# A change to a kernel

A Trainium2 kernel in Tile for eight cores. Each change is traced through the code before it is run; then its result is given, and at the end why.

## The inputs

From the reference program:

~~~python
D_MODEL = 1024
BATCH = 1
SEQ = 1024
DEPTH = 1
CHUNK = 64
N_META = 16
N_SB_HEADS = 8
SB_HEAD_DIM = 64
SB_WIDTH = N_SB_HEADS * SB_HEAD_DIM
CONV_CHANNELS = 512
CONV_KERNEL = 31
MIX_WIDTH = SB_WIDTH + CONV_CHANNELS
IN_COLS = 3 * SB_WIDTH + 2 * CONV_CHANNELS
D_FF = ((8 * D_MODEL // 3 + 255) // 256) * 256
QUERY_BLOCK = 128
EPS = 1e-6
kernel_name = "hybrid_stickbreak_conformer_conv_block"
_drawn_inputs = setup_float32
def setup_float32(seed: int = 0) -> dict:
    key = jax.random.key(0)
    ks = jax.random.split(key, 16)
    f32 = jnp.float32
    nrm = lambda k, shape, s: jax.random.normal(k, shape, f32) * s
    return {
        "x": jax.random.normal(ks[0], (BATCH, SEQ, D_MODEL), f32),
        "meta_tokens": nrm(ks[1], (N_META, D_MODEL), 1.0),
        "mix_norm_g": 1.0 + nrm(ks[2], (DEPTH, D_MODEL), 0.02),
        "w_in": nrm(ks[3], (DEPTH, D_MODEL, IN_COLS), D_MODEL ** -0.5),
        "conv_dw_w": nrm(ks[4], (DEPTH, CONV_KERNEL, CONV_CHANNELS), CONV_KERNEL ** -0.5),
        "conv_dw_b": nrm(ks[5], (DEPTH, CONV_CHANNELS), 0.02),
        "conv_ln_g": 1.0 + nrm(ks[6], (DEPTH, CONV_CHANNELS), 0.02),
        "conv_ln_b": nrm(ks[7], (DEPTH, CONV_CHANNELS), 0.02),
        "w_out": nrm(ks[8], (DEPTH, MIX_WIDTH, D_MODEL), MIX_WIDTH ** -0.5),
        "ffn_norm_g": 1.0 + nrm(ks[9], (DEPTH, D_MODEL), 0.02),
        "w_gate": nrm(ks[10], (DEPTH, D_MODEL, D_FF), D_MODEL ** -0.5),
        "w_up": nrm(ks[11], (DEPTH, D_MODEL, D_FF), D_MODEL ** -0.5),
        "w_down": nrm(ks[12], (DEPTH, D_FF, D_MODEL), D_FF ** -0.5),
        "final_norm_g": 1.0 + nrm(ks[13], (D_MODEL,), 0.02),
    }
def setup_float32(seed=0):
    import zlib
    import numpy as np
    out = dict(_drawn_inputs(seed))
    spreads = {}
    factors = {'mix_norm_g': 4.137,
     'conv_dw_b': 3.813,
     'conv_ln_g': 15.863,
     'conv_ln_b': 36.056,
     'ffn_norm_g': 4.37,
     'final_norm_g': 20.543}
    for name, (base, spread) in spreads.items():
        noise = np.random.default_rng([zlib.crc32(name.encode()), seed]).standard_normal(out[name].shape)
        drawn = base * np.exp(spread * noise) if base else spread * noise
        out[name] = __import__('jax').numpy.asarray(drawn.astype(out[name].dtype))
    for name, factor in factors.items():
        out[name] = (out[name] * factor).astype(out[name].dtype)
    return out
def setup_inputs():
    return {k: jnp.asarray(v).astype(jnp.bfloat16) for k, v in setup_float32(0).items()}
~~~

## The kernel

This version passes the check below.

~~~python
import concourse.bass as bass
import concourse.tile as tile
from concourse import mybir
from concourse.kernels.custom_comms.mesh import tile_mesh_alltoall_device
from concourse.libnrt import PhysicalAddress, get_dma_mask_from_physical
from concourse.replica_groups import logical_to_physical_core_id
BF = mybir.dt.bfloat16
F32 = mybir.dt.float32
AF = mybir.ActivationFunctionType
OP = mybir.AluOpType
GROUPS = [list(range(8))]
EPS = 1e-6
D = 1024
KT = 8
NT = 1040
FF = 2816
NEG = -1.0e30
def input_shard_spec():
    ax = ("core_a", "core_b", "hbm")
    return {
        "x": (None, ax, None),
        "conv_dw_w": (None, None, ax),
        "conv_dw_b": (None, ax),
    }
def kernel(tc, ins, outs):
    nc = tc.nc
    out = outs[0]
    x = ins["x"][0]
    meta = ins["meta_tokens"]
    SZ = 190 * 1024
    with tc.sbuf_pool(name="s", bufs=1) as sp, tc.psum_pool(name="ps", bufs=1) as psum:
        WG, WU, WD, WO = 0, 45056, 90112, 135168
        R2 = WO + 16384
        class Region:
            def __init__(self, base, end):
                self.at, self.end = base, end
            def size(self, shape, dt):
                n = 1
                for k in shape[1:]:
                    n *= k
                n *= 4 if dt == F32 else 2
                return -(-n // 32) * 32
            def tile(self, shape, dt, name):
                n = self.size(shape, dt)
                t = sp.tile(shape, dt, name=name, offset=self.at, bufs=1)
                self.at += n
                assert self.at <= self.end, (name, self.at)
                return t
            def later(self, shape, dt, name):
                at = self.at
                self.at += self.size(shape, dt)
                assert self.at <= self.end, (name, self.at)
                return lambda: sp.tile(shape, dt, name=name, offset=at, bufs=1)
            def ring(self, shape, dt, name, bufs):
                n = self.size(shape, dt)
                base = self.at
                self.at += n * bufs
                assert self.at <= self.end, (name, self.at)
                cnt = [0]
                def get():
                    i = cnt[0]
                    cnt[0] += 1
                    return sp.tile(shape, dt, name=f"{name}_{i}", offset=base + (i % bufs) * n)
                return get
        C = Region(R2, SZ)
        xown = C.tile([128, D], BF, "xown")
        ident = C.tile([128, 128], BF, "ident")
        ones = C.tile([128, 128], BF, "ones")
        mhalf = C.tile([128, 1], F32, "mhalf")
        scr = C.tile([128, 2], F32, "scr")
        gf = C.tile([128, 8], F32, "gf")
        lngf = C.tile([128, 4], F32, "lngf")
        lnbf = C.tile([128, 4], F32, "lnbf")
        glb = C.tile([128, D], BF, "glb")
        apk = C.tile([128, 4, 128], BF, "apk")
        cmx = C.tile([128, 4, 128], BF, "cmx")
        R3 = C.at
        B = Region(R3, SZ)
        A = Region(WD, WD + 45056)
        hm = [B.tile([128, 2, 128], BF, f"hm{i}") for i in range(4)]
        hall = [B.tile([128, 2, NT], BF, f"hall{i}") for i in range(4)]
        win = B.tile([128, KT, 5, 64], BF, "win")
        MT = B.at
        mt = B.tile([16, D], BF, "mt")
        mxs = B.tile([16, D], BF, "mxs")
        f32ring = B.ring([128, 512], F32, "f32", 4)
        print("proj end", B.at, SZ, flush=True)
        junk = sp.tile([128, D], BF, name="junk", offset=WD + 36000)
        xs = sp.tile([128, D], BF, name="xs", offset=WD + 38048)
        qT = A.tile([128, D], BF, "qT")
        kT = A.tile([128, NT], BF, "kT")
        tri = A.tile([128, 128], BF, "tri")
        hmeta = A.tile([128, KT, 16], BF, "hmeta")
        nones = A.tile([128, 128], BF, "nones")
        nident = A.tile([128, 128], BF, "nident")
        mask = A.tile([128, 128], BF, "mask")
        mask8 = A.tile([128, 16], BF, "mask8")
        vsb = A.tile([128, 9, 64], BF, "vsb")
        mgs = A.tile([128, 16], F32, "mgs")
        mtg = A.tile([64, 16], F32, "mtg")
        U = A.tile([128, 15 + NT // 2], BF, "U")
        sw = A.tile([128, 16, 2, 64], BF, "sw")
        i2 = A.tile([128, 64], BF, "i2")
        dw = A.tile([31, 2, 64], BF, "dw")
        gm = A.tile([128, KT], BF, "gm")
        gmr = A.tile([KT, 128], BF, "gmr")
        cr = A.tile([16, 128], BF, "cr")
        w2 = A.tile([128, 32], BF, "w2")
        dwb = A.tile([128, 1], BF, "dwb")
        dwbf = A.tile([128, 1], F32, "dwbf")
        sm = A.tile([128, 8], F32, "sm")
        sm2 = A.tile([128, 8], F32, "sm2")
        st6 = A.tile([128, 6], F32, "st6")
        mv = A.tile([128, 4], F32, "mv")
        apay = A.tile([128, 8, 64], BF, "apay")
        arecv = A.tile([128, 8, 64], BF, "arecv")
        cn = A.tile([128, 512], BF, "cn")
        make_SP = A.later([128, 5120], BF, "SP")
        make_LB = A.later([128, 4736 + 8 * 112], BF, "LB")
        make_C = A.later([128, 3680], BF, "C")
        print("att end", A.at, WD + 45056, flush=True)
        wo = sp.tile([128, KT, D], BF, name="wo", offset=WO)
        wg = sp.tile([128, KT, FF], BF, name="wg", offset=WG)
        wu = sp.tile([128, KT, FF], BF, name="wu", offset=WU)
        chunks = [(i * 512, min(512, FF - i * 512)) for i in range(6)]
        ET = mybir.EngineType
        region = tc.manual_schedule()
        region.__enter__()
        if True:
            uses = {}
            def bank(name, shape, dt, *banks):
                k = uses.get(banks, 0)
                uses[banks] = k + 1
                return psum.tile(shape, dt, name=f"{name}_{banks[0]}_{k}", offset=2048 * banks[k % len(banks)])
            qk = [bank("qk", [128, 512], F32, g) for g in range(2)]
            ccp = [bank("cc", [128, 512], F32, 2 + g) for g in range(2)]
            def rstd(dst, tmp, src, n):
                nc.gpsimd.tensor_scalar(tmp, src, EPS, None, op0=OP.add)
                nc.gpsimd.tensor_tensor(out=dst, in0=tmp, in1=mhalf[:n], op=OP.pow)
            wos = ins["w_out"][0].rearrange("(kt p) n -> p kt n", p=128)
            wgs = ins["w_gate"][0].rearrange("(kt p) n -> p kt n", p=128)
            wus = ins["w_up"][0].rearrange("(kt p) n -> p kt n", p=128)
            wlist = []
            for kt in (4, 5, 6, 7, 0, 1, 2, 3):
                wlist.append((wo[:, kt], wos[:, kt], wo[:, kt, 0:1]))
            for (o, n) in chunks:
                for dst, src in ((wg, wgs), (wu, wus)):
                    step = 4 if n < 512 else 1 if o < 1536 else 2
                    for k in range(0, KT, step):
                        wlist.append((dst[:, k : k + step, o : o + n], src[:, k : k + step, o : o + n], dst[:, k, o : o + 1]))
            wpos = [0]
            def weights(upto):
                for d, s, _ in wlist[wpos[0] : upto]:
                    nc.sync.dma_start(out=d, in_=s)
                wpos[0] = max(wpos[0], upto)
            def hold(src, copy):
                g = wlist[wpos[0]][2]
                copy(g[0 : src.shape[0]], src)
            with tc.collective(replica_groups=GROUPS, shared_outs=[h[:] for h in hall], sems=4) as cc:
                nc.sync.dma_start(out=xown[:], in_=x[:, :])
                nc.scalar.dma_start(out=mt[:], in_=meta[:, :])
                nc.scalar.dma_start(out=gmr[:], in_=ins["mix_norm_g"][0].rearrange("(kt p) -> kt p", p=128))
                pid = nc.sync.partition_id()
                win_src = ins["w_in"][0].rearrange("(kt p) (f e) -> p kt f e", p=128, f=5)
                def load_win(f):
                    nc.sync.dma_start(out=win[:, :, f], in_=win_src[:, :, f, bass.ds(pid * 64, 64)])
                for f in (0, 1, 3, 4):
                    load_win(f)
                nc.sync.dma_start(out=cr[0:4], in_=ins["conv_ln_g"][0].rearrange("(j p) -> j p", p=128))
                nc.sync.dma_start(out=cr[4:8], in_=ins["conv_ln_b"][0].rearrange("(j p) -> j p", p=128))
                nc.sync.dma_start(out=cr[8:16], in_=ins["ffn_norm_g"][0].rearrange("(kt p) -> kt p", p=128))
                nc.vector.memset(apay[:], 0.0)
                nc.vector.memset(scr[:], 0.0)
                nc.vector.memset(mhalf[:], -0.5)
                nc.vector.memset(ones[:], 1.0)
                nc.vector.memset(nones[:], -1.0)
                nc.vector.memset(mask[:], 0.0)
                nc.vector.memset(w2[:], 0.0)
                nc.vector.memset(U[:, 0:15], 0.0)
                nc.vector.memset(qT[64:128], 0.0)
                nc.vector.memset(kT[64:128], 0.0)
                nc.vector.memset(mask8[:], 0.0)
                nc.scalar.activation(scr[:, 1:2], scr[:, 0:1], AF.Tanh)
                nc.gpsimd.memset(ident[:], 1.0)
                nc.gpsimd.affine_select(ident[:], ident[:], pattern=[[1, 128]], compare_op=OP.is_equal, fill=0.0, base=0, channel_multiplier=-1)
                for k in range(2):
                    nc.gpsimd.dma_start(out=dw[:, k], in_=ins["conv_dw_w"][0])
                dwb_src = ins["conv_dw_b"][0].rearrange("(c o) -> c o", o=1)
                nc.gpsimd.dma_start(out=dwb[0:64], in_=dwb_src, allow_slow_non_contiguous=True)
                nc.scalar.activation(junk[:, 0:576], xown[:, 0:576], AF.Square, scale=1.0 / 32.0, accum_out=sm[:, 0:1])
                nc.vector.scalar_tensor_tensor(junk[:, 576:1024], in0=xown[:, 576:1024], scalar=1.0 / 1024.0, in1=xown[:, 576:1024], op0=OP.mult, op1=OP.mult, accum_out=sm[:, 3:4])
                nc.vector.scalar_tensor_tensor(sm[:, 1:2], in0=sm[:, 0:1], scalar=EPS, in1=sm[:, 3:4], op0=OP.add, op1=OP.add)
                nc.gpsimd.tensor_tensor(out=sm[:, 2:3], in0=sm[:, 1:2], in1=mhalf[:], op=OP.pow)
                nc.scalar.activation(mxs[:], mt[:], AF.Square, scale=1.0 / 32.0, accum_out=sm2[:16, 0:1])
                rstd(sm2[:16, 2:3], sm2[:16, 1:2], sm2[:16, 0:1], 16)
                warm = bank("warm", [128, 512], F32, 4)
                def warmup(n):
                    for _ in range(n):
                        nc.tensor.matmul(warm[:], lhsT=apay[:, 0:2].rearrange("p a b -> p (a b)"), rhs=apay[:].rearrange("p a b -> p (a b)"), start=True, stop=True)
                warmup(7)
                gmp = bank("gmp", [128, KT], BF, 5)
                nc.tensor.transpose(gmp[:], gmr[:], ident[0:KT, 0:KT])
                nc.vector.tensor_copy(gm[:], gmp[:])
                warmup(2)
                for q in range(4):
                    s = slice(q * 256, q * 256 + 256)
                    nc.vector.tensor_scalar(xs[:, s], xown[:, s], sm[:, 2:3], None, op0=OP.mult)
                for q in range(4):
                    hp = bank("hp", [128, 2, 128], BF, 6, 7)
                    for k in range(2):
                        kt = q * 2 + k
                        nc.tensor.transpose(hp[:, k], xs[:, kt * 128 : (kt + 1) * 128], ident[:])
                    nc.vector.tensor_tensor(out=hm[q][:], in0=hp[:], in1=gm[:, 2 * q : 2 * q + 2].unsqueeze(2).broadcast_to([128, 2, 128]), op=OP.mult)
                if True:
                    for q in range(4):
                        cc.remote_dma_broadcast_einops(hall[q][:, :, 16:NT], hm[q][:], remote_sem=cc.sems[q], repeat="R p k t -> S p k (R t)")
                    nc.vector.tensor_copy(win[:, 0, 2, 0:1], hm[3][:, 0, 0:1])
                    load_win(2)
                    nc.sync.dma_start(out=dwb[64:128], in_=dwb_src, allow_slow_non_contiguous=True)
                    weights(32)
                    warmup(6)
                    nc.scalar.mul(mxs[:], mt[:], sm2[:16, 2:3])
                    mp = bank("mp", [128, KT, 16], BF, 5)
                    for kt in range(KT):
                        nc.tensor.transpose(mp[:, kt], mxs[:, kt * 128 : (kt + 1) * 128], ident[:16, :16])
                    wt = bank("wt", [128, 32], BF, 4)
                    crp = bank("crp", [128, 16], BF, 7)
                    nc.tensor.transpose(crp[:], cr[:], ident[0:16, 0:16])
                    nc.tensor.transpose(wt[:, 0:31], dw[:].rearrange("j a c -> j (a c)"), ident[0:31, 0:31])
                    nc.vector.tensor_tensor(out=hmeta[:], in0=mp[:], in1=gm[:].unsqueeze(2).broadcast_to([128, KT, 16]), op=OP.mult)
                    nc.vector.tensor_scalar(lngf[:], crp[:, 0:4], 0.5, None, op0=OP.mult)
                    nc.vector.tensor_scalar(lnbf[:], crp[:, 4:8], 0.5, None, op0=OP.mult)
                    nc.vector.tensor_copy(gf[:], crp[:, 8:16])
                    nc.vector.tensor_copy(i2[0:64], ident[0:64, 0:64])
                    nc.vector.tensor_copy(i2[64:128], ident[64:128, 64:128])
                    nc.vector.tensor_scalar(w2[0:64, 1:32], wt[0:64, 0:31], 0.5, None, op0=OP.mult)
                    nc.vector.tensor_scalar(w2[64:128, 0:31], wt[64:128, 0:31], 0.5, None, op0=OP.mult)
                    nc.gpsimd.affine_select(mask[:], mask[:], pattern=[[1, 128]], compare_op=OP.is_gt, fill=NEG, base=0, channel_multiplier=-1)
                    nc.gpsimd.tensor_scalar(nident[:], ident[:], -1.0, None, op0=OP.mult)
                    nc.gpsimd.memset(tri[:], -1.0)
                    nc.gpsimd.affine_select(tri[:], tri[:], pattern=[[-1, 128]], compare_op=OP.is_gt, fill=0.0, base=0, channel_multiplier=1)
                    nc.gpsimd.affine_select(mask8[:], mask8[:], pattern=[[0, 16]], compare_op=OP.is_ge, fill=NEG, base=-112, channel_multiplier=1)
                    nc.gpsimd.affine_select(mask8[:], mask8[:], pattern=[[1, 16]], compare_op=OP.is_gt, fill=NEG, base=112, channel_multiplier=-1)
                    for p2 in range(2):
                        st = 1 - p2
                        w2v = w2[:].rearrange("p (d two) -> p d two", two=2)[:, :, st : st + 1]
                        nc.gpsimd.tensor_tensor(
                            out=sw[:, :, p2, :],
                            in0=i2[:].unsqueeze(1).broadcast_to([128, 16, 64]),
                            in1=w2v.broadcast_to([128, 16, 64]),
                            op=OP.mult,
                        )
                    for q in range(4):
                        cc.wait_inc(cc.sems[q], 16, acquire=[hall[q][:]])
            for q in range(4):
                nc.vector.tensor_copy(hall[q][:, :, 0:16], hmeta[:, 2 * q : 2 * q + 2])
            def hpos(kt, lo, n):
                return hall[kt // 2][:, kt % 2, lo : lo + n]
            def wcol(kt, f):
                return win[:, kt, f : f + 2].rearrange("p a b -> p (a b)")
            def mm(out_, kt, f, rhs):
                nc.tensor.matmul(out_, lhsT=wcol(kt, f), rhs=rhs, start=kt == 0, stop=kt == KT - 1)
            def gate(g, a, t, n, s0):
                nc.scalar.activation(t, g, AF.Tanh, scale=0.5)
                def mul():
                    for p in range(2):
                        nc.vector.scalar_tensor_tensor(
                            U[p * 64 : (p + 1) * 64, 15 + s0 : 15 + s0 + n // 2],
                            in0=t.rearrange("c (s two) -> c s two", two=2)[:, :, p],
                            scalar=1.0,
                            in1=a.rearrange("c (s two) -> c s two", two=2)[:, :, p],
                            op0=OP.add,
                            op1=OP.mult,
                        )
                return mul
            def project_conv(g, lo, hi):
                for kt in range(lo, hi):
                    mm(ccp[g][:], kt, 3, hpos(kt, 16 + 512 * g, 512))
            def project_qk(lo, hi):
                for g in (1, 0):
                    for kt in range(lo, hi):
                        mm(qk[g][:], kt, 0, hpos(kt, 16 + 512 * g, 512))
            mq = bank("mq", [128, 3, 64], F32, 5)
            for q in range(4):
                for g in range(2):
                    if q == 3:
                        project_conv(g, 2 * q, 2 * q + 2)
                project_qk(2 * q, 2 * q + 2)
                if q == 0:
                    for kt in range(KT):
                        mm(mq[:, 0, 0:16], kt, 0, hmeta[:, kt])
                    for kt in range(KT):
                        mm(mq[:, 2, 0:16], kt, 3, hmeta[:, kt])
                for g in range(2):
                    if q < 3:
                        project_conv(g, 2 * q, 2 * q + 2)
            nc.vector.tensor_copy(kT[0:64, 0:16], mq[64:128, 0, 0:16])
            nc.vector.tensor_copy(mgs[:], mq[:, 2, 0:16])
            mul_m = gate(mgs[64:128], mgs[0:64], mtg[:], 16, 0)
            t0_, t1_ = f32ring(), f32ring()
            mul_0 = gate(ccp[0][64:128], ccp[0][0:64], t0_[0:64], 512, 8)
            mul_1 = gate(ccp[1][64:128], ccp[1][0:64], t1_[0:64], 512, 264)
            mul_m()
            vp = bank("vp", [128, 8, 64], F32, 7)
            def project_v(r):
                d = vp[:, r] if r < 8 else vq[:]
                for kt in range(KT):
                    nc.tensor.matmul(d, lhsT=hpos(kt, min(128 * r, NT - 128), 128), rhs=win[:, kt, 2], start=kt == 0, stop=kt == KT - 1)
            nc.scalar.copy(qT[0:64, 512:1024], qk[1][0:64])
            nc.scalar.activation(scr[:, 1:2], scr[:, 0:1], AF.Softplus)
            nc.vector.tensor_copy(kT[0:64, 528:1040], qk[1][64:128])
            nc.vector.tensor_copy(kT[0:64, 16:528], qk[0][64:128])
            mul_0()
            mul_1()
            vq = bank("vq", [128, 64], F32, 3)
            nc.gpsimd.tensor_copy(dwbf[:], dwb[:])
            cpay = sp.tile([64, 8, 128], BF, name="cpay", offset=MT)
            crecv = sp.tile([64, 8, 128], BF, name="crecv", offset=MT + 2048)
            SP, LB, CC = make_SP(), make_LB(), make_C()
            groups = [[(1, 8), (1, 7), (1, 6)], [(1, 5)], [(1, 4)], [(1, 3)], [(1, 2)], [(1, 1)], [(1, 0)], [(0, 4), (0, 3), (0, 2)], [(0, 1)], [(0, 0)]]
            def first(h, m):
                return max(128 * m - 16, 512 * h)
            where = {}
            at = 0
            for b, members in enumerate(groups):
                o = 0
                for h, m in members:
                    n = 512 * h + 512 - first(h, m)
                    pad = 112 if first(h, m) == 128 * m - 16 else 0
                    if pad:
                        nc.gpsimd.memset(LB[:, at : at + pad], 0.0)
                    where[h, m] = (b, o, n, at + pad)
                    o += n
                    at += pad + n
            def piece(m):
                b, o, n, _ = where[m]
                return SP[:, b * 512 + o : b * 512 + o + n]
            def lb(m):
                _, _, n, at = where[m]
                return LB[:, at : at + n]
            later = {}
            at = 0
            for h in (1, 0):
                top = 4 * h + 4
                later[h, top] = piece((h, top))
                for m in range(top - 1, 0, -1):
                    n = where[h, m][2]
                    later[h, m] = CC[:, at : at + n]
                    at += n
            on_act = (3, 4, 5, 6)
            def scores(b):
                z = bank("z", [128, 512], F32, 4, 5, 6)
                ops = []
                for h, m in groups[b]:
                    _, o, n, _ = where[h, m]
                    f = first(h, m)
                    k0 = min(128 * m, NT - 128)
                    ops.append((z[:, o : o + n], kT[:, k0 : k0 + 128], qT[:, f : f + n]))
                    skip = f - (128 * m - 16)
                    if skip < 128:
                        e = min(128 - skip, n)
                        ops.append((z[:, o : o + e], ident[:], mask8[:] if m == 8 else mask[:, skip : skip + e]))
                for k, (d, l, r) in enumerate(ops):
                    nc.tensor.matmul(d, lhsT=l, rhs=r, start=k == 0, stop=k == len(ops) - 1)
                w = sum(where[m][2] for m in groups[b])
                if b in on_act:
                    (m,) = groups[b]
                    nc.scalar.activation(piece(m), z[:], AF.Softplus, scale=0.125)
                    nc.scalar.activation(lb(m), z[:], AF.Softplus, scale=-0.125)
                    return
                s32 = f32ring()
                nc.scalar.activation(s32[:, :w], z[:, :w], AF.Softplus, scale=0.125)
                if b == 0:
                    nc.scalar.copy(qT[0:64, 0:512], qk[0][0:64])
                nc.gpsimd.tensor_copy(SP[:, 512 * b : 512 * b + w], s32[:, :w])
                for m in groups[b]:
                    _, o, n, _ = where[m]
                    nc.vector.scalar_tensor_tensor(lb(m), in0=z[:, o : o + n], scalar=0.125, in1=s32[:, o : o + n], op0=OP.mult, op1=OP.subtract)
                for h, m in groups[b]:
                    _, o, n, _ = where[h, m]
                    if (h, m + 1) in where and m and n > where[h, m + 1][2]:
                        e = n - where[h, m + 1][2]
                        nc.gpsimd.tensor_copy(later[h, m][:, :e], s32[:, o : o + e])
            def add_later(h, m):
                n, n1 = where[h, m][2], where[h, m + 1][2]
                nc.vector.tensor_tensor(out=later[h, m][:, n - n1 : n], in0=piece((h, m))[:, n - n1 : n], in1=later[h, m + 1], op=OP.add)
            on_dve = (4, 5, 6)
            def weigh(b):
                p = bank("p", [128, 512], F32, 0, 1, 5, 6, 4)
                ops = []
                for h, m in groups[b]:
                    _, o, n, _ = where[h, m]
                    d = p[:, o : o + n]
                    ops.append((d, tri[:], piece((h, m))))
                    if b not in on_dve:
                        ops.append((d, nident[:] if b in on_act else ident[:], lb((h, m))))
                    if (h, m + 1) in later:
                        n1 = where[h, m + 1][2]
                        ops.append((p[:, o + n - n1 : o + n], nones[:], later[h, m + 1]))
                for k, (d, l, r) in enumerate(ops):
                    nc.tensor.matmul(d, lhsT=l, rhs=r, start=k == 0, stop=k == len(ops) - 1)
                if b in on_dve:
                    (m,) = groups[b]
                    t = f32ring()
                    nc.vector.tensor_tensor(out=t[:], in0=p[:], in1=lb(m), op=OP.subtract if b in on_act else OP.add)
                    nc.scalar.activation(lb(m), t[:], AF.Exp)
                    return
                for m in groups[b]:
                    _, o, n, _ = where[m]
                    nc.scalar.activation(lb(m), p[:, o : o + n], AF.Exp)
            def values(av, i):
                h = i // 4
                for m in range(i + 2):
                    c = where[h, m][3] - first(h, m) + 128 * i
                    nc.tensor.matmul(av, lhsT=LB[:, c : c + 128], rhs=vsb[:, m], start=m == 0, stop=m == i + 1)
            def conv(cv, lo, hi):
                for d in range(lo, hi):
                    nc.tensor.matmul(cv[:], lhsT=sw[:, d].rearrange("p a b -> p (a b)"), rhs=U[:, d + 8 : d + 8 + 512], start=d == 0, stop=d == 15)
            def conv_send(cv):
                for p in range(2):
                    nc.scalar.activation(
                        cpay[:].rearrange("c r (s two) -> c (r s) two", two=2)[:, :, p],
                        cv[p * 64 : (p + 1) * 64],
                        AF.Identity,
                        bias=dwbf[p * 64 : (p + 1) * 64],
                    )
                weights(50)
                tile_mesh_alltoall_device(tc, crecv[:], cpay[:], replica_groups=GROUPS)
            def conv_norm():
                ct = bank("ct", [128, 512], BF, 3)
                for c in range(8):
                    nc.tensor.transpose(ct[:, c * 64 : (c + 1) * 64], crecv[:, c], ident[0:64, 0:64])
                nc.vector.bn_stats(st6[:], ct[:])
                nc.vector.bn_aggr(mv[:, 0:2], st6[:])
                rstd(mv[:, 3:4], mv[:, 2:3], mv[:, 1:2], 128)
                return ct
            def conv_affine(ct):
                nc.vector.scalar_tensor_tensor(mv[:, 2:3], in0=mv[:, 0:1], scalar=-1.0, in1=mv[:, 3:4], op0=OP.mult, op1=OP.mult)
                nc.vector.tensor_scalar(cn[:], ct[:], mv[:, 3:4], mv[:, 2:3], op0=OP.mult, op1=OP.add)
            def conv_back():
                ctb = bank("ctb", [128, 4, 128], BF, 2)
                for j in range(4):
                    nc.tensor.transpose(ctb[:, j], cn[:, j * 128 : (j + 1) * 128], ident[:])
                return ctb
            def conv_silu(ctb):
                y, th = f32ring(), f32ring()
                for j in range(4):
                    nc.vector.tensor_scalar(y[:, j * 128 : (j + 1) * 128], ctb[:, j], lngf[:, j : j + 1], lnbf[:, j : j + 1], op0=OP.mult, op1=OP.add)
                nc.scalar.activation(th[:], y[:], AF.Tanh)
                def last():
                    nc.vector.scalar_tensor_tensor(cmx[:].rearrange("p a b -> p (a b)"), in0=th[:], scalar=1.0, in1=y[:], op0=OP.add, op1=OP.mult)
                return last
            def out_residual(m):
                nc.tensor.matmul(ho[m // 4][:, m % 4], lhsT=xown[:, m * 128 : (m + 1) * 128], rhs=ident[:], start=m % 4 == 0, stop=False)
            def out_conv(m):
                hm = ho[m // 4][:, m % 4]
                cs = slice(m * 128, (m + 1) * 128)
                for j in range(4):
                    nc.tensor.matmul(hm, lhsT=wo[:, 4 + j, cs], rhs=cmx[:, j], start=False, stop=False)
            cv = bank("cv", [128, 512], F32, 2)
            cv = bank("cv", [128, 512], F32, 2)
            fills = [lambda r=r: project_v(r) for r in range(5)]
            fills += [lambda d=d: conv(cv, d, d + 1) for d in range(16)]
            fills += [lambda r=r: project_v(r) for r in range(5, 9)]
            def fill(n):
                for _ in range(n):
                    if fills:
                        fills.pop(0)()
            adds = {0: [(1, 7), (1, 6)], 1: [(1, 5)], 2: [(1, 4)], 3: [(1, 3)], 4: [(1, 2)], 5: [(1, 1)], 7: [(0, 3), (0, 2)], 8: [(0, 1)]}
            fill(4)
            prev = None
            for b, n in ((0, 1), (1, 0), (2, 3), (3, 4), (4, 4), (5, 5), (6, 1), (7, 1), (8, 1), (9, 1)):
                scores(b)
                for h, j in adds.get(prev, ()):
                    add_later(h, j)
                prev = b
                fill(n)
                if b == 7:
                    conv_send(cv)
            nc.scalar.activation(scr[:, 1:2], scr[:, 0:1], AF.Exp)
            nc.vector.tensor_copy(vsb[:, 0:8], vp[:])
            nc.vector.tensor_copy(vsb[:, 8], vq[:])
            for b in (0, 1, 2, 3, 4):
                weigh(b)
            ct = conv_norm()
            weigh(5)
            conv_affine(ct)
            for b in (6, 7):
                weigh(b)
            ctb = conv_back()
            weigh(8)
            silu_last = conv_silu(ctb)
            silu_last()
            weigh(9)
            nc.scalar.activation(scr[:, 1:2], scr[:, 0:1], AF.Silu)
            for h, pb in ((1, 7), (0, 3)):
                av = bank("av", [128, 4, 64], F32, pb)
                for i in range(4 * h + 3, 4 * h - 1, -1):
                    values(av[:, i - 4 * h], i)
                nc.vector.tensor_copy(apay[:, 4 * h : 4 * h + 4], av[:])
            hold(apay[:, 0, 0:1], nc.vector.tensor_copy)
            tile_mesh_alltoall_device(tc, arecv[:], apay[:], replica_groups=GROUPS)
            ho = [bank("ho", [128, 4, 128], F32, 5 + i) for i in range(2)]
            for m in range(8):
                out_residual(m)
            for m in range(4):
                out_conv(m)
            ap = bank("ap", [128, 4, 128], BF, 0)
            for j in range(4):
                nc.tensor.transpose(ap[:, j], arecv[:, 2 * j : 2 * j + 2].rearrange("p a b -> p (a b)"), ident[:])
            nc.vector.tensor_copy(apk[:], ap[:])
            for m in range(4, 8):
                out_conv(m)
            weights(len(wlist))
            F = Region(R3, SZ)
            hT = F.tile([128, 8, 128], BF, "hT")
            hTr = F.tile([128, 8, 128], BF, "hTr")
            sq = F.tile([128, 8, 128], BF, "sq")
            aT = F.tile([128, 22, 128], BF, "aT")
            oL = F.tile([128, 512], BF, "oL")
            oR = F.tile([128, 512], BF, "oR")
            t0 = F.tile([128, 768], F32, "t0")
            junk2 = F.tile([128, 512], BF, "junk2")
            ms = F.tile([128, 4], F32, "ms")
            ms3 = F.tile([128, 6], F32, "ms3")
            rs = F.tile([128, 128], F32, "rs")
            re = F.tile([128, 128], F32, "re")
            idf = F.tile([128, 128], F32, "idf")
            gr = F.ring([128, 4, 128], F32, "gs", 2)
            slr = F.ring([128, 4, 128], F32, "sl", 2)
            ur = F.ring([128, 4, 128], F32, "us", 2)
            for m in range(8):
                hm = ho[m // 4][:, m % 4]
                for j in range(4):
                    nc.tensor.matmul(hm, lhsT=wo[:, j, m * 128 : (m + 1) * 128], rhs=apk[:, j], start=False, stop=j == 3 and m % 4 == 3)
                if m % 4 == 3:
                    nc.vector.tensor_tensor(out=hT[:, m - 3 : m + 1], in0=ho[m // 4][:], in1=gf[:, m - 3 : m + 1].unsqueeze(2).broadcast_to([128, 4, 128]), op=OP.mult)
                    nc.scalar.activation(sq[:, m - 3 : m + 1], ho[m // 4][:], AF.Square, scale=1.0 / 32.0)
                    nc.scalar.copy(hTr[:, m - 3 : m + 1], ho[m // 4][:])
        if True:
            wd = sp.tile([128, 22, D], BF, name="wd", offset=WD)
            wds = ins["w_down"][0].rearrange("(f p) n -> p f n", p=128)
            nc.sync.dma_start(out=glb[:], in_=ins["final_norm_g"].rearrange("(o n) -> o n", o=1).broadcast_to([128, D]))
            quarters = [(0, 512, 2), (512, 256, 4), (768, 256, 4)]
            for o, n, step in quarters:
                for f in range(0, 22, step):
                    e = min(22, f + step)
                    nc.sync.dma_start(out=wd[:, f:e, o : o + n], in_=wds[:, f:e, o : o + n])
            def up(ci):
                o, n = chunks[ci]
                nf = n // 128
                g = bank("g", [128, 4, 128], F32, 2, 3)
                u = bank("u", [128, 4, 128], F32, 0, 1)
                for kt in range(KT):
                    for f in range(nf):
                        nc.tensor.matmul(g[:, f], lhsT=wg[:, kt, o + f * 128 : o + f * 128 + 128], rhs=hT[:, kt], start=kt == 0 and f == 0, stop=kt == KT - 1 and f == nf - 1)
                if ci == 0:
                    ss = bank("ss", [128, 2, 128], F32, 4)
                    for m in range(8):
                        nc.tensor.matmul(ss[:, 0, 0:1], lhsT=sq[:, m], rhs=ones[:, 0:1], start=m == 0, stop=m == 7)
                    nc.vector.tensor_scalar(ms[:, 2:3], ss[:, 0, 0:1], EPS, None, op0=OP.add)
                    nc.gpsimd.tensor_tensor(out=ms[:, 3:4], in0=ms[:, 2:3], in1=mhalf[:], op=OP.pow)
                    nc.vector.tensor_copy(re[:], ms[:, 3:4].broadcast_to([128, 128]))
                    nc.vector.tensor_copy(idf[:], ident[:])
                for kt in range(KT):
                    for f in range(nf):
                        nc.tensor.matmul(u[:, f], lhsT=wu[:, kt, o + f * 128 : o + f * 128 + 128], rhs=hT[:, kt], start=kt == 0 and f == 0, stop=kt == KT - 1 and f == nf - 1)
                if ci == 0:
                    nc.tensor.matmul(ss[:, 1], lhsT=re[:], rhs=idf[:], start=True, stop=True)
                    nc.vector.tensor_copy(rs[:], ss[:, 1])
                gs, sl, us = gr(), slr(), ur()
                rb = rs[:].unsqueeze(1).broadcast_to([128, nf, 128])
                nc.vector.tensor_tensor(out=gs[:, :nf], in0=g[:, :nf], in1=rb, op=OP.mult)
                nc.scalar.activation(sl[:, :nf], gs[:, :nf], AF.Silu)
                nc.vector.tensor_tensor(out=us[:, :nf], in0=u[:, :nf], in1=rb, op=OP.mult)
                nc.vector.tensor_tensor(out=aT[:, ci * 4 : ci * 4 + nf], in0=us[:, :nf], in1=sl[:, :nf], op=OP.mult)
            for ci in range(6):
                up(ci)
            root = nc.partition_id(engines=[ET.SP, ET.Activation])
            dn = [bank("dn", [128, n], F32, 5 + i) for i, (_, n, _) in enumerate(quarters)]
            nc.scalar.activation(scr[:, 1:2], mhalf[:], AF.Abs_reciprocal_sqrt)
            for i, (o, n, _) in enumerate(quarters):
                for m in range(n // 128):
                    nc.tensor.matmul(dn[i][:, m * 128 : (m + 1) * 128], lhsT=hTr[:, o // 128 + m], rhs=ident[:], start=m == 0, stop=False)
                for f in range(22):
                    nc.tensor.matmul(dn[i][:], lhsT=aT[:, f], rhs=wd[:, f, o : o + n], start=False, stop=f == 21)
                nc.scalar.activation(junk2[:, :n], dn[i][:], AF.Square, scale=1.0 / 32.0, accum_out=ms3[:, i : i + 1])
                if i < 2:
                    nc.vector.tensor_tensor(out=t0[:, o : o + n], in0=dn[i][:], in1=glb[:, o : o + n], op=OP.mult)
                if i == 1:
                    nc.vector.scalar_tensor_tensor(ms3[:, 3:4], in0=ms3[:, 0:1], scalar=EPS, in1=ms3[:, 1:2], op0=OP.add, op1=OP.add)
            nc.scalar.activation(ms3[:, 4:5], ms3[:, 2:3], AF.Abs_reciprocal_sqrt, bias=ms3[:, 3:4])
            nc.vector.tensor_scalar(oL[:], t0[:, 0:512], ms3[:, 4:5], None, op0=OP.mult)
            nc.scalar.mul(oR[:, 0:256], t0[:, 512:768], ms3[:, 4:5])
            nc.vector.scalar_tensor_tensor(oR[:, 256:512], in0=dn[2][:], scalar=ms3[:, 4:5], in1=glb[:, 768:1024], op0=OP.mult, op1=OP.mult)
            nc.sync.dma_start(out=out[0, 0:128, 0:512], in_=oL[:])
            nc.scalar.dma_start(out=out[0, 0:128, 512:1024], in_=oR[:])
            parts = [oL, oR]
            every = [sp.tile([128, 7, 512], BF, name=f"every{i}", offset=WO + 7168 * i) for i in range(2)]
            with tc.collective(replica_groups=GROUPS, shared_outs=[e[:] for e in every], sems=14) as cc:
                for arm in tc.SwitchCoreId([mybir.EngineType.Pool], n=128):
                    rank = arm.logical % 8
                    first = arm.logical - rank
                    to = logical_to_physical_core_id(first, arm.node_id_4)
                    if rank:
                        pa = PhysicalAddress.from_phys(to, node_id=arm.node_id_4)
                        for i in range(2):
                            cc.remote_dma(
                                every[i][:, rank - 1],
                                parts[i][:],
                                remote_sem=cc.sems[i * 7 + rank - 1],
                                pid=pa.pnc,
                                routing_id=pa.rid,
                                dma_engine_mask=get_dma_mask_from_physical(int(arm) % 128, to),
                            )
                    else:
                        cc.wait_entry_barrier(synchronizes=[e[:] for e in every])
                        for i in range(2):
                            for r in range(1, 8):
                                src = logical_to_physical_core_id(first + r, arm.node_id_4)
                                n = bin(get_dma_mask_from_physical(src, to)).count("1")
                                cc.wait_inc(cc.sems[i * 7 + r - 1], n, acquire=[every[i][:, r - 1]])
            with tc.If(root == 0):
                for i in range(2):
                    for r in range(1, 8):
                        eng = nc.sync if r % 2 else nc.scalar
                        eng.dma_start(out=out[0, r * 128 : (r + 1) * 128, i * 512 : (i + 1) * 512], in_=every[i][:, r - 1])
            region.__exit__(None, None, None)
~~~

## The check

Each version is built for the chip and then run in the instruction-level simulator with its race detector on. The run must end, and the outputs must be finite and agree with the reference within bounds. A version can fail by a data race, a semaphore race, a deadlock, NaN or inf, wrong values, a read of memory that it has not written, or a refusal by the build. The simulator fills memory that was never written with NaN and refuses most reads of bytes that still belong to an earlier tile. Tile gives a tile its slot at its first write; tiles of one tag take their slots in the order in which the code first writes them, while other ready work may be reordered; a deadlock over slots is found when the kernel is built.

## Change 1, to the kernel above

~~~diff
--- before.py
+++ after.py
@@ -347,7 +347,7 @@
                     n = where[h, m][2]
                     later[h, m] = CC[:, at : at + n]
                     at += n
-            on_act = (3, 4, 5, 6)
+            on_act = (3, 4)
             def scores(b):
                 z = bank("z", [128, 512], F32, 4, 5, 6)
                 ops = []
@@ -469,29 +469,26 @@
             adds = {0: [(1, 7), (1, 6)], 1: [(1, 5)], 2: [(1, 4)], 3: [(1, 3)], 4: [(1, 2)], 5: [(1, 1)], 7: [(0, 3), (0, 2)], 8: [(0, 1)]}
             fill(4)
             prev = None
-            for b, n in ((0, 1), (1, 0), (2, 3), (3, 4), (4, 4), (5, 5), (6, 1), (7, 1), (8, 1), (9, 1)):
+            for b, n in ((0, 1), (1, 0), (2, 1), (3, 3), (4, 3), (5, 2), (6, 2), (7, 2), (8, 2), (9, 5)):
                 scores(b)
                 for h, j in adds.get(prev, ()):
                     add_later(h, j)
                 prev = b
                 fill(n)
-                if b == 7:
-                    conv_send(cv)
             nc.scalar.activation(scr[:, 1:2], scr[:, 0:1], AF.Exp)
+            conv_send(cv)
+            for b in (0, 1, 2, 3, 4, 5):
+                weigh(b)
+            ct = conv_norm()
+            weigh(6)
             nc.vector.tensor_copy(vsb[:, 0:8], vp[:])
             nc.vector.tensor_copy(vsb[:, 8], vq[:])
-            for b in (0, 1, 2, 3, 4):
-                weigh(b)
-            ct = conv_norm()
-            weigh(5)
             conv_affine(ct)
-            for b in (6, 7):
-                weigh(b)
+            weigh(7)
+            weigh(8)
             ctb = conv_back()
-            weigh(8)
+            weigh(9)
             silu_last = conv_silu(ctb)
-            silu_last()
-            weigh(9)
             nc.scalar.activation(scr[:, 1:2], scr[:, 0:1], AF.Silu)
             for h, pb in ((1, 7), (0, 3)):
                 av = bank("av", [128, 4, 64], F32, pb)
@@ -500,6 +497,7 @@
                 nc.vector.tensor_copy(apay[:, 4 * h : 4 * h + 4], av[:])
             hold(apay[:, 0, 0:1], nc.vector.tensor_copy)
             tile_mesh_alltoall_device(tc, arecv[:], apay[:], replica_groups=GROUPS)
+            silu_last()
             ho = [bank("ho", [128, 4, 128], F32, 5 + i) for i in range(2)]
             for m in range(8):
                 out_residual(m)
~~~

### Trace

1. The diff, hunk by hunk.
 - `on_act` goes from (3, 4, 5, 6) to (3, 4). Groups 5 and 6 change path in `scores` and `weigh`, touching `f32ring`, SP and LB.
 - The fill counts per group change, and `conv_send(cv)` leaves the loop to stand after the Exp table touch. This concerns cv (bank 2), cpay and crecv.
 - The two `vsb` copies, which read vp (bank 7) and vq (bank 3), move from before `weigh(0)` to after `weigh(6)`. `conv_norm` moves to after `weigh(5)`, `conv_back` to after `weigh(8)`, and `conv_silu` to after `weigh(9)`.
 - `silu_last()` moves behind the second all-to-all and ahead of `ho`. It touches y, th and cmx.

2. Groups 5 and 6 numerically. Group 5 is [(1, 1)] and group 6 is [(1, 0)], each of width 512. In `scores` they now run `nc.scalar.activation(s32...Softplus, scale=0.125)`, a gpsimd copy into `SP[:, 512 * b : 512 * b + w]`, and lb = 0.125·z − s32. That is −softplus(−z), where the old branch stored +softplus(−z). Does `weigh` follow the sign? Both groups are in `on_dve`, and `op=OP.subtract if b in on_act else OP.add` now picks add: p + lb. The sign agrees. The GpSimd copy is SBUF to SBUF, and the vector instruction takes one PSUM tensor, so the operands are legal.

3. Does the later-copy loop write something new? For (1, 1), n = 512 and (1, 2) also has n = 512, so `n > where[h, m + 1][2]` is false. For (1, 0), m is 0. Nothing is added, and `add_later(1, 1)` after `scores(6)` reads a piece written in `scores(5)`.

4. `f32ring` has 4 slots. In order: t0_ 0, t1_ 1, scores 0, 1, 2 take 2, 3, 0; scores 5, 6, 7, 8, 9 take 1, 2, 3, 0, 1; weigh 4, 5, 6 take 2, 3, 0; y takes 1 and th takes 2. Is each predecessor finished earlier in code order? Score 5 follows t1_, last read in `mul_1()`. Weigh 4 follows score 6's s32. y follows score 9's, and th follows weigh 4's t, read by its Exp. Every last reader stands earlier in the code, and no ring tile follows th before `silu_last`, so holding y and th longer takes nothing from a successor.

5. Fill counts. The list has 5 + 16 + 4 = 25 entries. The new plan is 4 + 1 + 0 + 1 + 3 + 3 + 2 + 2 + 2 + 2 + 5 = 25, so all are issued. The last, `project_v(8)`, writes vq at b = 9. The sixteen conv steps are entries 6 to 21, all before the moved `conv_send(cv)`. cv is complete when it is sent.

6. PSUM banks of the score and weight tiles. z cycles 4, 5, 6 and p cycles 0, 1, 5, 6, 4. p for groups 0 to 9 lies on 0, 1, 5, 6, 4, 0, 1, 5, 6, 4. Their earlier owners (qk, z) are read within or before `scores(9)`, so those order forward. ctb in bank 2 follows cv, read by `conv_send`. av for h = 1 in bank 7 follows vp, and the vp copy still stands before it.

7. Bank 3 is left. Its owners up to the second all-to-all are ccp[1], then `vq = bank("vq", [128, 64], F32, 3)`, then `ct = bank("ct", [128, 512], BF, 3)` inside `conv_norm`, then av for h = 0. vq is written in `project_v(8)` and read once, in `nc.vector.tensor_copy(vsb[:, 8], vq[:])`. Where does this read now stand relative to ct? The order is `ct = conv_norm()`, `weigh(6)`, the vp copy, the vq copy, `conv_affine(ct)`. So ct is created and first written while vq still has a reader ahead. Before the change the vq copy came first.

8. Following that order as the machine would. The first transpose into ct needs vq's place, the same offset 2048·3. A tile's release depends on all its accessors, so the transpose waits for the vq copy on the Vector engine. In the Vector queue, `conv_norm` has placed `nc.vector.bn_stats(st6[:], ct[:])` and `bn_aggr` ahead of the vq copy, and `bn_stats` needs ct's transposes. The Trainium skill's PSUM page states that the VectorE queue is strict FIFO, so the copy cannot pass `bn_stats`. The loop is: ct transpose → release of vq → vq copy → behind `bn_stats` → ct transpose.

9. Could some reordering open the loop? The block lies between `region = tc.manual_schedule()` and `region.__exit__`, so the written order is the issue order on these engines. There is a second strand: `weigh(6)`'s matmuls stand on TensorE behind the ct transposes, and its vector add (6 is in `on_dve`) also precedes the vq copy. Both strands point the same way. Could vq and ct share bank 3 without waiting, ct using other columns? No: both stand at the same offset 2048·3 of one pool, and a PSUM tile is padded to a bank, so they take the same place whichever columns they use.

10. If instead the transpose went ahead without the release, the vq copy would read bytes owned by ct, which would be a stale read. A release that depends on all accessors makes the wait come first, so this is only the second candidate.

11. Remaining places. `silu_last()` still precedes every `out_conv`, so cmx has a writer before its readers. `conv_affine` follows `rstd`, and `conv_back` follows `conv_affine`. vsb is written before `values`. `hold` still uses position 50, since `weights(50)` comes earlier in `conv_send`.

12. Weighing. The arithmetic of the new `on_act`, the ring slots and the fills close. The moved vq copy does not: ct takes bank 3 ahead of vq's only reader, on an in-order Vector queue, on every schedule. The forecast is a deadlock over the PSUM slot, expected when the kernel is built. A refused read of vq's bytes is the lesser possibility.

Verdict before the run: it deadlocks (chance of passing: 4 in 100).

### Result

The version deadlocked.

~~~text
concourse.bass_interp.DeadlockException: Deadlock detected!
Tile ct_3_2_652 (needed by I-653, InstMatmult from kernel.py::432) is waiting for a slot of tag 'offset=6144 bytes=2048 bufs=1 align_bytes=32' of pool 'ps' (bufs=1); all of that tag's slots are held by vq_3_1_389.
If the tiles on a line above must be live at the same time, raise bufs= for their tag or give some of them another tag.
If tiles on the same bytes must be live at the same time, give one of them other bytes, for example with offset= or a larger ring window.
Core 0, ins I-654, InstMatmult from kernel.py::432 deadlocked waiting for instruction I-653, InstMatmult from kernel.py::432 to start in instruction I-654
Core 0, ins I-655, InstMatmult from kernel.py::432 deadlocked waiting for instruction I-654, InstMatmult from kernel.py::432 to start in instruction I-655
Core 0, ins I-657, InstMatmult from kernel.py::432 deadlocked waiting for instruction I-655, InstMatmult from kernels/tile_own_5
~~~

## Trying a fix

Steps 7 and 8 found this fault. The waiting tile ct_3_2_652, needed by I-653, is `conv_norm`'s ct; the holder vq_3_1_389 is vq, and offset=6144 is bank 3. The moved `vsb[:, 8]` copy must again precede `ct = conv_norm()`; the `vp` copy, in bank 7, can stay.

~~~diff
--- before.py
+++ after.py
@@ -480,8 +480,8 @@
             for b in (0, 1, 2, 3, 4, 5):
                 weigh(b)
+            nc.vector.tensor_copy(vsb[:, 8], vq[:])
             ct = conv_norm()
             weigh(6)
             nc.vector.tensor_copy(vsb[:, 0:8], vp[:])
-            nc.vector.tensor_copy(vsb[:, 8], vq[:])
             conv_affine(ct)
             weigh(7)
~~~

With the copy ahead of `bn_stats`, it needs only `project_v(8)`, which is issued earlier on TensorE, so vq is released before ct's first transpose. Every `values` call still follows both `vsb` copies. No tile or count is added. A second fault could hide behind the deadlock, such as one in the delayed `silu_last()` or the new path of groups 5 and 6, but the ring slots, bank successions and signs close. A pass is likely. Chance of passing: 91 in 100.

The patched version passed the check.

The run confirms that the deadlock is gone and the outputs pass; the patched version was not run on a chip. The patch cures the fault. It gives up only the later place of the `vsb[:, 8]` copy; before the `weigh` loop, where it stood before change 1, should also do, though that was not run. The forecast's "it needs only `project_v(8)`" is too narrow: in the Vector queue the copy also follows the subtract of `weigh(4)` and the add of `weigh(5)`, whose matmuls precede ct's transposes.

## Why change 1 failed

The deciding rule is the message's: one slot, held until the older tile is released. That the Vector queue keeps order is the Trainium skill's PSUM page (strict FIFO); that the region keeps written order is suggested by `tc.manual_schedule()`, whose source is not printed. Before change 1 both `vsb` copies stood before `weigh(0)`, and so before `conv_norm()`.

On a chip. The build stops while the instructions are being ordered, so no program exists and nothing reaches a chip.

The trace in hindsight. The forecast was right, and by the true cause. Steps 7 and 8 decide the case and hold. Recounted, the fills (25 against 25) and the ring slots (`y` 1, `th` 2) agree with the code. Step 2 leaves out the factor 0.125 inside both softplus terms: `lb` is −softplus(−0.125·z) on the new path and was +softplus(−0.125·z) on the old one; its argument on the sign is unaffected. Step 9 rested on a guess, that `tc.manual_schedule()` makes the written order the issue order; its source is not printed, though the deadlock agrees with it. The result settles step 10's doubt: the build waited for the slot, so no read of `vq`'s bytes under `ct` was reached. The patched version has the copy earlier and lacks that hazard too. The other closed steps (`on_act`, ring, `silu_last`) are consistent with its pass.

To carry over. When a change moves the copy that drains a PSUM tile, find the next tile that takes its slot and check that the copy still precedes, in its engine's order, every instruction that waits for that tile's writes, directly or through another engine's queue.
